# A change to a kernel

A Trainium2 kernel in Tile. Each change is traced through the code before it is run; then its result is given, and at the end why.

## The inputs

From the reference program:

~~~python
D_MODEL = 1024
BATCH = 1
SEQ = 128
DEPTH = 1
DEC_BATCH = 1
DEC_SEQ = 1024
PAST_LEN = 128
GRID_W = 64
POOL_GROUPS = 4
POOL_GROUP_WIDTH = 128
POOL_WIDTH = POOL_GROUPS * POOL_GROUP_WIDTH
POOL_WINDOWS = (2, 4, 8, 16)
LRU_WIDTH = D_MODEL
LRU_HEADS = 16
LRU_HEAD_DIM = LRU_WIDTH // LRU_HEADS
CONV_WIDTH = 4
CONV_LEFT = 2
LRU_C = 8.0
N_EXPERTS = 16
EXPERT_FF = 2048
CAPACITY_FACTOR = 2
N_MOD = 6
IN_WIDTH = POOL_WIDTH + LRU_WIDTH + 2 * D_MODEL
EPS = 1e-6
kernel_name = 'hybrid_pool_rglru_ecmoe_diffusion_step'
_drawn_inputs = setup_inputs
def setup_inputs(seed: int = 0) -> dict:
    key = jax.random.key(seed)
    ks = jax.random.split(key, 32)
    f32 = jnp.float32
    D, P, R, H, Dh, E, F = D_MODEL, POOL_WIDTH, LRU_WIDTH, LRU_HEADS, LRU_HEAD_DIM, N_EXPERTS, EXPERT_FF
    def nrm(k, shape, s):
        return jax.random.normal(k, shape, f32) * s
    a0 = jax.random.uniform(ks[19], (DEPTH, 2, R), f32, 0.9, 0.999)
    return {
        'x_prompt': nrm(ks[0], (BATCH, SEQ, D), 1.0),
        'x_sample': nrm(ks[1], (DEC_BATCH, DEC_SEQ, D), 1.0),
        'state_lru': nrm(ks[2], (DEC_BATCH, DEPTH, 2, R), 0.5),
        'c': nrm(ks[3], (DEC_BATCH, D), 1.0),
        'c_ctx': nrm(ks[4], (D,), 1.0),
        'norm1_g': 1.0 + nrm(ks[5], (DEPTH, D), 0.02),
        'norm2_g': 1.0 + nrm(ks[6], (DEPTH, D), 0.02),
        'final_g': 1.0 + nrm(ks[7], (D,), 0.02),
        'w_mod': nrm(ks[8], (DEPTH, D, N_MOD * D), 0.5 * D ** -0.5),
        'b_mod': nrm(ks[9], (DEPTH, N_MOD * D), 0.02),
        'w_in': nrm(ks[10], (DEPTH, D, IN_WIDTH), D ** -0.5),
        'pool_w': nrm(ks[11], (DEPTH, POOL_GROUPS, POOL_GROUP_WIDTH, POOL_GROUP_WIDTH), POOL_GROUP_WIDTH ** -0.5),
        'pool_scale': 1.0 + nrm(ks[12], (DEPTH, P), 0.02),
        'conv_w': nrm(ks[13], (DEPTH, CONV_WIDTH, R), CONV_WIDTH ** -0.5),
        'conv_b': nrm(ks[14], (DEPTH, R), 0.02),
        'lru_wr': nrm(ks[15], (DEPTH, 2, H, Dh, Dh), Dh ** -0.5),
        'lru_br': nrm(ks[16], (DEPTH, 2, R), 0.02),
        'lru_wi': nrm(ks[17], (DEPTH, 2, H, Dh, Dh), Dh ** -0.5),
        'lru_bi': nrm(ks[18], (DEPTH, 2, R), 0.02),
        'lru_lambda': jnp.log(a0) - jnp.log1p(-a0),
        'w_br_pool': nrm(ks[20], (DEPTH, P, D), P ** -0.5),
        'w_br_lru': nrm(ks[21], (DEPTH, R, D), R ** -0.5),
        'w_out': nrm(ks[22], (DEPTH, D, D), D ** -0.5),
        'router_w': nrm(ks[23], (DEPTH, D, E), D ** -0.5),
        'exp_w1': nrm(ks[24], (DEPTH, E, D, F), D ** -0.5),
        'exp_w3': nrm(ks[25], (DEPTH, E, D, F), D ** -0.5),
        'exp_w2': nrm(ks[26], (DEPTH, E, F, D), F ** -0.5),
    }
def setup_inputs(seed=0):
    import zlib
    import numpy as np
    out = dict(_drawn_inputs(seed))
    spreads = {}
    factors = {'state_lru': 6.698,
     'norm1_g': 3.91,
     'norm2_g': 8.0,
     'final_g': 7.812,
     'pool_scale': 8.0,
     'lru_br': 8.0,
     'lru_bi': 7.358,
     'conv_b': 3.486}
    for name, (base, spread) in spreads.items():
        noise = np.random.default_rng([zlib.crc32(name.encode()), seed]).standard_normal(out[name].shape)
        drawn = base * np.exp(spread * noise) if base else spread * noise
        out[name] = jnp.asarray(drawn.astype(out[name].dtype))
    for name, factor in factors.items():
        out[name] = (out[name] * factor).astype(out[name].dtype)
    return out
~~~

## The kernel

This version passes the check below. Parts that the changes do not touch are left out, as marked.

~~~python
from contextlib import ExitStack
import concourse.bass as bass
import concourse.tile as tile
from concourse import mybir
from concourse._compat import with_exitstack
from concourse.masks import make_identity
F32 = mybir.dt.float32
F32R = mybir.dt.float32r
BF16 = mybir.dt.bfloat16
I32 = mybir.dt.int32
U32 = mybir.dt.uint32
AF = mybir.ActivationFunctionType
OP = mybir.AluOpType
AX = mybir.AxisListType
PSUM = bass.MemoryType.PSUM
DRAM = bass.MemoryType.DRAM
P = 128
D = 1024
KD = D // P
SP = 128
SL = 1024
T = SP + SL
NT = T // P
CH = 384
NCH = T // CH
PW = 512
KP = PW // P
E = 16
# ... lines 29 to 32 left out
S = CAP + PCAP
EPS = 1e-6
LW = 1161
LT = 1158
LL = 130
GW = 64
WINDOWS = (2, 4, 8, 16)
@with_exitstack
def hybrid_step_kernel(ctx: ExitStack, tc: tile.TileContext, x_prompt, x_sample, state_lru, c, c_ctx,
                       norm1_g, norm2_g, final_g, w_mod, b_mod, w_in, pool_w, pool_scale, conv_w, conv_b,
                       lru_wr, lru_br, lru_wi, lru_bi, lru_lambda, w_br_pool, w_br_lru, w_out, router_w,
                       exp_w1, exp_w3, exp_w2, y_prompt, y_sample, new_state):
    nc = tc.nc
    V, A, G, PE, SY = nc.vector, nc.scalar, nc.gpsimd, nc.tensor, nc.sync
    def x_rows(i):
        return x_prompt[0] if i == 0 else x_sample[0, (i - 1) * P:i * P, :]
    const = ctx.enter_context(tc.tile_pool(name="const", bufs=1))
    dram = ctx.enter_context(tc.tile_pool(name="dram", bufs=1, space=DRAM))
    tpp = ctx.enter_context(tc.tile_pool(name="tpp", bufs=2, space=PSUM))
# ... lines 52 to 58 stand in the diff
    hn_d = dram.tile([T, D], F32, name="hn_d")
    x3_d = dram.tile([SL, D], F32, name="x3_d")
    wstk = ExitStack()
    wp = wstk.enter_context(tc.tile_pool(name="wp", bufs=3, side="right"))
    p1 = ExitStack()
    big = p1.enter_context(tc.tile_pool(name="big", bufs=1))
    pst = ExitStack()
    ini = pst.enter_context(tc.tile_pool(name="ini", bufs=1))
    par_a = ini.tile([P, P], F32, name="par_a")
    par_b = ini.tile([P, P], F32, name="par_b")
# ... lines 69 to 79 stand in the diff
    for nm, ap, n in (("state", state_lru, 16), ("bm", b_mod, 48), ("ps", pool_scale, 4)):
        IB[nm] = ofs
        A.dma_start(par_b[ofs:ofs + n], flat(ap, n))
        ofs += n
    n_b = ofs
    ident = const.tile([P, P], F32, name="ident")
    make_identity(nc, ident)
    col_a = const.tile([P, P], F32, name="col_a")
    col_b = const.tile([P, P], F32, name="col_b")
    tpa = tp_tile()
    PE.transpose(tpa[:, :n_a], par_a[:n_a], ident[:n_a, :n_a])
    A.copy(col_a[:, :n_a], tpa[:, :n_a])
    tpb = tp_tile()
    PE.transpose(tpb[:, :n_b], par_b[:n_b], ident[:n_b, :n_b])
    V.tensor_copy(col_b[:, :n_b], tpb[:, :n_b])
    def ca(nm, j):
        return col_a[:, IA[nm] + j:IA[nm] + j + 1]
    def cb(nm, j):
        return col_b[:, IB[nm] + j:IB[nm] + j + 1]
    sil = const.tile([P, 2, KD], F32, name="sil")
    A.activation(sil[:, 0, :], col_a[:, IA["ctx"]:IA["ctx"] + KD], AF.Silu)
# ... lines 101 to 103 left out
    cond = const.tile([P, KD, P], F32R, name="cond")
# ... lines 105 to 117 left out
    def softplus():
        A.activation(l_a, lamc, AF.Abs)
        A.activation(l_e, l_a, AF.Exp, scale=-1.0)
        V.tensor_scalar(l_z, l_e, 2.0, None, op0=OP.add)
        V.reciprocal(l_z, l_z)
        V.tensor_tensor(l_z, l_e, l_z, op=OP.mult)
        V.tensor_tensor(l_q, l_z, l_z, op=OP.mult)
        V.tensor_scalar(l_a, l_q, 1.0 / 17.0, 1.0 / 15.0, op0=OP.mult, op1=OP.add)
        for n in (13, 11, 9, 7, 5, 3, 1):
            V.tensor_tensor(l_a, l_a, l_q, op=OP.mult)
            V.tensor_scalar(l_a, l_a, 1.0 / n, None, op0=OP.add)
        V.tensor_tensor(l_a, l_a, l_z, op=OP.mult)
        V.tensor_scalar(l_e, lamc, -1.0, 0.0, op0=OP.mult, op1=OP.max)
        V.scalar_tensor_tensor(l_a, l_a, 2.0, l_e, op0=OP.mult, op1=OP.add)
        V.tensor_scalar(pk, l_a, 8.0, None, op0=OP.mult)
        V.tensor_scalar(nk, l_a, -8.0, None, op0=OP.mult)
    def rms(ss, tag, n):
        v = const.tile([P, n], F32, name=f"rv_{tag}")
        r = const.tile([P, n], F32, name=f"rr_{tag}")
        q = const.tile([P, n], F32, name=f"rq_{tag}")
        def go(s):
            V.tensor_scalar(v[:, s], ss[:, s], 1.0 / D, EPS, op0=OP.mult, op1=OP.add)
            A.activation(r[:, s], v[:, s], AF.Sqrt)
            V.reciprocal(q[:, s], r[:, s])
            V.tensor_tensor(q[:, s], q[:, s], v[:, s], op=OP.mult)
            V.tensor_tensor(q[:, s], q[:, s], r[:, s], op=OP.add)
            V.tensor_scalar(q[:, s], q[:, s], 0.5, None, op0=OP.mult)
            V.reciprocal(r[:, s], q[:, s])
# ... lines 146 to 152 stand in the diff
    ss2 = const.tile([P, NT], F32, name="ss2")
    ss3 = const.tile([P, NT], F32, name="ss3")
# ... lines 155 to 162 stand in the diff
        return acc.tile([P, 3, 512], F32, name="a3")
    def split(raw):
        hi = wp.tile([P, 1024], F32R, name="hi")
        lo = wp.tile([P, 1024], F32R, name="lo")
        sh = list(raw.shape[1:])
        h, l = hi, lo
        if len(sh) == 2:
            h = hi[:, :sh[0] * sh[1]].rearrange("p (a b) -> p a b", a=sh[0])
            l = lo[:, :sh[0] * sh[1]].rearrange("p (a b) -> p a b", a=sh[0])
        A.copy(h, raw)
        V.tensor_tensor(l, raw, h.bitcast(F32), op=OP.subtract)
        return h, l
    def raw_tile():
        return wp.tile([P, 1024], F32, name="raw", bufs=4)
    def mm3(out, whi, wlo, xhi, xlo, first, last):
        PE.matmul(out, whi, xhi, start=first, stop=False)
        PE.matmul(out, whi, xlo, start=False, stop=False)
        PE.matmul(out, wlo, xhi, start=False, stop=last)
    hn_hi = big.tile([P, KD, T], F32R, name="hn_hi", tag="H1")
    hn_lo = big.tile([P, KD, T], F32R, name="hn_lo", tag="H2")
# ... lines 183 to 281 stand in the diff
    for a, b in ((0, 2), (LL, LL + 2), (1156, LW)):
        G.memset(vpad[:, a:b], 0.0)
    graw = lp.tile([P, 4, P], F32, name="graw")
    G.memset(graw, 0.0)
    LR = {}
# ... lines 287 to 298 stand in the diff
            V.scalar_tensor_tensor(vc, vpad[:, o:o + LT], ca("cw", 8 * k + j), vc, op0=OP.mult, op1=OP.add)
        vhi = lp.tile([P, LT], F32R, name="vhi")
        vlo = lp.tile([P, LT], F32R, name="vlo")
        V.tensor_copy(vhi, vc)
        G.tensor_tensor(vlo, vc, vhi.bitcast(F32), op=OP.subtract)
        ghi = lp.tile([P, 4, P], F32R, name="ghi")
        glo = lp.tile([P, 4, P], F32R, name="glo")
        V.tensor_copy(ghi, graw)
        V.tensor_tensor(glo, graw, ghi.bitcast(F32), op=OP.subtract)
        if j + 1 < KD:
            load_gates(j + 1)
        LR[j] = (vc, vhi, vlo, ghi, glo)
    def gates(j):
        vc, vhi, vlo, ghi, glo = LR[j]
        gt = []
        for m in range(4):
            a3 = acc_tile()
            for ch in range(3):
                cs = slice(ch * 386, (ch + 1) * 386)
                mm3(a3[:, ch, :386], ghi[:, m, :], glo[:, m, :], vhi[:, cs], vlo[:, cs], True, True)
            r = lp.tile([P, LT], F32, name="gate", bufs=4)
            A.activation(r.rearrange("p (a b) -> p a b", a=3), a3[:, :, :386], AF.Sigmoid,
                         bias=ca("br" if m < 2 else "bi", 8 * (m % 2) + j))
            gt.append(r)
        tt = []
        for z in range(2):
            t = lp.tile([P, LT], F32, name="lt", bufs=2)
            A.activation(t, gt[z], AF.Tanh, scale=pk[:, 8 * z + j:8 * z + j + 1])
            tt.append(t)
        for z in range(2):
# ... lines 329 to 335 stand in the diff
            A.activation(tt[z], tt[z], AF.Sqrt)
            V.tensor_tensor(gt[2 + z], gt[2 + z], tt[z], op=OP.mult)
        for z in range(2):
            for n, (a, b) in enumerate(((0, SP), (LL, LL + SL))):
                init = 0.0 if n == 0 else cb("state", 8 * z + j)
                o, aa, uu = (t[:, a:b] for t in (tt[z], gt[z], gt[2 + z]))
                if z:
                    o, aa, uu = o[:, ::-1], aa[:, ::-1], uu[:, ::-1]
# ... lines 344 to 358 stand in the diff
        pp = pool_sb["pool"] = ppk.enter_context(tc.tile_pool(name="pp", bufs=1))
        pool_sb["pad"] = ppad = pp.tile([P, PADT], F32, name="ppad")
        G.memset(ppad, 0.0)
        pool_sb["icl"] = icl = pp.tile([P, 4, GW], F32, name="icl")
        pool_sb["icp"] = icp = pp.tile([P, 4, P], F32, name="icp")
        for g, w in enumerate(WINDOWS):
            for t, n in ((icl, GW), (icp, P)):
                G.memset(t[:, g, :], 1.0 / w)
                for q in range(w // 2):
# ... lines 368 to 375 stand in the diff
        V.tensor_tensor(pwl, pwr, pwh.bitcast(F32), op=OP.subtract)
    def pool_evac(g, a3):
        pp, ppad = pool_sb["pool"], pool_sb["pad"]
        lat = ppad[:, :PADL].rearrange("p (r c) -> p r c", c=80)[:, :, 8:8 + GW]
        pro = ppad[:, PADL + 8:PADL + 8 + SP]
        A.copy(pro, a3[:, 0, :SP])
        A.copy(lat[:, 0:4], a3[:, 0, SP:CH].rearrange("p (r c) -> p r c", c=GW))
        for q in range(2):
            A.copy(lat[:, 4 + 6 * q:10 + 6 * q], a3[:, 1 + q, :CH].rearrange("p (r c) -> p r c", c=GW))
        cur, a, b = ppad, 0, PADT
        bufs = [pp.tile([P, PADT], F32, name=f"pw{i}") for i in range(2)]
        for n in range(g + 1):
            nx = bufs[n % 2]
            l, r = (1, 0) if n == 0 else (1 << (n - 1), 1 << (n - 1))
            V.tensor_tensor(nx[:, a + l:b - r], cur[:, a:b - r - l], cur[:, a + l + r:b], op=OP.add)
            cur, a, b = nx, a + l, b - r
        pl = bufs[(g + 1) % 2][:, :T]
        cl = cur[:, :PADL].rearrange("p (r c) -> p r c", c=80)[:, :, 8:8 + GW]
        cp = cur[:, PADL + 8:PADL + 8 + SP]
        pll = pl[:, SP:].rearrange("p (r c) -> p r c", c=GW)
        icb = pool_sb["icl"][:, g, None, :].to_broadcast([P, 16, GW])
        V.tensor_tensor(pll, cl, icb, op=OP.mult)
# ... lines 398 to 407 stand in the diff
        a3 = acc_tile()
        for ch in range(NCH):
            cs = slice(ch * CH, (ch + 1) * CH)
            mm3(a3[:, ch, :CH], pool_sb["pwh"][:, g, :], pool_sb["pwl"][:, g, :], ph[:, cs], plo[:, cs], True, True)
# ... lines 412 to 425 stand in the diff
            hi, lo = w[h]
            for k in range(4):
# ... lines 428 to 436 stand in the diff
            V.scalar_tensor_tensor(modcol[:, 2 + z, :], modc[:, 2, z, :8], 1.0, col_a[:, IA["n2"]:IA["n2"] + KD],
                                   op0=OP.add, op1=OP.mult)
            V.tensor_copy(modcol[:, 4 + z, :], modc[:, 1, z, 8:])
# ... lines 440 to 551 stand in the diff
            A.copy(mg_hi[:, j, :], g)
# ... lines 553 to 564 stand in the diff
    wo_lo = big.tile([P, KD, D], F32R, name="wo_lo", tag="H1")
    wos = []
    for k in range(4):
        wos.append(raw_tile())
        SY.dma_start(wos[k], w_out[0, k * P:(k + 1) * P, :])
    for k in range(KD):
        for h in range(2):
            hs = slice(h * 512, (h + 1) * 512)
            A.copy(wo_hi[:, k, hs], wos[k][:, hs])
            (G if k % 4 == 3 else V).tensor_tensor(wo_lo[:, k, hs], wos[k][:, hs], wo_hi[:, k, hs].bitcast(F32),
                                                   op=OP.subtract)
# ... lines 576 to 589 stand in the diff
    def load_mrows(z):
        mrows[z] = (tk.tile([P, D], F32, name="s2r", bufs=1), tk.tile([P, D], F32, name="t2r", bufs=1))
        SY.dma_start(mrows[z][0], row(2 + z))
        SY.dma_start(mrows[z][1], row(4 + z))
    for z in range(2):
        SY.dma_start(g1r[z], row(z))
    load_mrows(0)
    x2s = {}
    def project(i, h):
# ... lines 599 to 605 stand in the diff
        for k in range(KD):
            mm3_t(ps, mg_hi[:, k, ts], mg_lo[:, k, ts], wo_hi[:, k, hs], wo_lo[:, k, hs], k == 0, k == KD - 1)
        tmp = tk.tile([P, 512], F32, name="tmp", bufs=1)
        V.tensor_tensor(tmp, ps, g1r[z][:, hs], op=OP.mult)
        V.tensor_tensor(x2s[i][:, hs], x2s[i][:, hs], tmp, op=OP.add)
    def mm3_t(out, xhi, xlo, whi, wlo, first, last):
        PE.matmul(out, xhi, whi, start=first, stop=False)
        PE.matmul(out, xlo, whi, start=False, stop=False)
        PE.matmul(out, xhi, wlo, start=False, stop=last)
    hns = {}
    def norm2(i):
        z = 1 if i else 0
        x2 = x2s[i]
        hn = tk.tile([P, D], F32, name="hn", bufs=2)
        A.activation(hn, x2, AF.Square, accum_out=ss2[:, i:i + 1])
        go2(slice(i, i + 1))
        V.scalar_tensor_tensor(hn, x2, rs2[:, i:i + 1], mrows[z][0], op0=OP.mult, op1=OP.mult)
        V.tensor_tensor(hn, hn, mrows[z][1], op=OP.add)
# ... lines 624 to 629 left out
    def router(i):
# ... lines 631 to 638 left out
        for k in range(KD):
            PE.matmul(t[:E, :P], rw[:, k, :], ht[:, k, :], start=k == 0, stop=k == KD - 1)
        lt = tk.tile([E, P], F32, name="lt2")
        A.copy(lt, t[:E, :P])
        t = tp_tile()
        PE.transpose(t[:, :E], lt, ident[:E, :E])
        A.copy(lg[:, i, :], t[:, :E])
    steps = [(0, 0), (1, 0)]
    for i in range(NT):
        steps.append((i, 1))
        if i + 2 < NT:
            steps.append((i + 2, 0))
    done = []
    for i, h in steps:
        project(i, h)
        if h == 1:
            if done:
                router(done.pop())
            norm2(i)
            done.append(i)
# ... lines 659 to 664 stand in the diff
    V.tensor_reduce(mx, lg, axis=AX.X, op=OP.max)
    V.tensor_tensor(lg, lg, mx[:, :, None].to_broadcast([P, NT, E]), op=OP.subtract)
    A.activation(lg, lg, AF.Exp)
    V.tensor_reduce(mx, lg, axis=AX.X, op=OP.add)
    V.reciprocal(mx, mx)
    V.tensor_tensor(lg, lg, mx[:, :, None].to_broadcast([P, NT, E]), op=OP.mult)
    for g in range(3):
        t = tp_tile()
        for q in range(3):
            PE.transpose(t[:E, q * P:(q + 1) * P], lg[:, 3 * g + q, :], ident)
        A.copy(aff[:, g * CH:(g + 1) * CH], t[:E, :CH])
    pval = sm.tile([E, PCAP], F32, name="pval")
    pidx = sm.tile([E, PCAP], U32, name="pidx")
    pixf = sm.tile([E, PCAP], F32, name="pixf")
    lval = sm.tile([E, CAP], F32, name="lval")
    lidx = sm.tile([E, CAP], U32, name="lidx")
    lixf = sm.tile([E, CAP], F32, name="lixf")
    def choose(a, val, idx, n):
        for r in range(n // 8):
            s = slice(8 * r, 8 * r + 8)
# ... lines 685 to 710 left out
    ep = pe.enter_context(tc.tile_pool(name="ep", bufs=1, reuse_waits="tile"))
# ... lines 712 to 725 left out
    RB, HB = 3, 6
    raw, hl = {}, {}
    def load_chunk(n):
        if n < NC:
            r = ep.tile([P, 4, 512], F32, name="raw", bufs=RB)
            SY.dma_start(r, chunks[n].rearrange("(k p) f -> p k f", p=P))
            raw[n] = r
    def split_chunk(n):
# ... lines 734 to 736 left out
        hi = ep.tile([P, 4, 512], F32R, name="hi", bufs=HB)
        lo = ep.tile([P, 4, 512], BF16, name="lo", bufs=HB)
# ... lines 739 to 743 left out
    def x_fetch(src, idx, tag="xg"):
        xg = ep.tile([P, D], F32, name="xg", tag=tag, bufs=2 if tag == "rows" else 1)
        G.indirect_dma_start(out=xg, out_offset=None, in_=src,
                             in_offset=bass.IndirectOffsetOnAxis(ap=idx, axis=0))
# ... lines 748 to 755 left out
    def x_cols(e, xg):
        if e % 8 == 0:
            pg = x_fetch(hn_d[:, :], pgi[:, e // 8:e // 8 + 1], "rows")
            xp = ep.tile([P, KD, P], F32, name="xp")
# ... lines 760 to 765 left out
        x2 = ep.tile([P, KD, 2 * S], F32R, name="x2", bufs=2)
# ... lines 767 to 772 left out
    G.iota(iot, pattern=[[1, P]], base=0, channel_multiplier=0, allow_small_or_imprecise_dtypes=True)
# ... lines 774 to 797 left out
        G.indirect_dma_start(out=x3_d[:, :], out_offset=bass.IndirectOffsetOnAxis(ap=lgi[:, e:e + 1], axis=0),
                             in_=rows, in_offset=None, compute_op=OP.add)
# ... lines 800 to 821 left out
    X = {0: x_cols(0, x_fetch(hn_d[:, :], lgn[:, 0:1]))}
# ... lines 823 to 826 left out
    for e in range(E):
        x2, xb = X.pop(e)
# ... lines 829 to 878 left out
    A.dma_start(fg, bass.AP(tensor=final_g.tensor, offset=final_g.offset, ap=[[0, P], [1, D]]))
# ... lines 880 to 883 left out
            x3 = ep.tile([P, 4, 512], F32, name="raw", bufs=RB).rearrange("p a b -> p (a b)")[:, :D]
            SY.dma_start(x3, x3_d[(i - 1) * P:i * P, :])
        o = ep.tile([P, D], F32, name="rows", bufs=2)
        A.activation(o, x3, AF.Square, accum_out=ss3[:, i:i + 1])
# ... lines 888 to 895 left out
def kernel(**inputs):
# ... lines 897 to 903 left out
    for name in _INS:
        a = _np.ascontiguousarray(inputs[name])
        arrays[f"in_{name}_dram"] = a
        args.append(nc.dram_tensor(f"in_{name}_dram", a.shape, _mybir.dt.from_np(a.dtype), kind="ExternalInput").ap())
    for i, (shape, dtype) in enumerate(_OUTS):
        dt = _mybir.dt.from_np(_np.dtype(dtype))
        args.append(nc.dram_tensor(f"out_{i}_dram", shape, dt, kind="ExternalOutput").ap())
# ... lines 911 to 914 left out
~~~

## The check

Each version is built for the chip and then run in the instruction-level simulator with its race detector on. The run must end, and the outputs must be finite and agree with the reference within bounds. A version can fail by a data race, a semaphore race, a deadlock, NaN or inf, wrong values, a read of memory that it has not written, or a refusal by the build. The simulator fills memory that was never written with NaN and refuses most reads of bytes that still belong to an earlier tile. Tile gives a tile its slot at its first write; tiles of one tag take their slots in the order in which the code first writes them, while other ready work may be reordered; a deadlock over slots is found when the kernel is built.

## Change 1, to the kernel above

~~~diff
--- before.py
+++ after.py
@@ -52,7 +52,8 @@
     ctx.enter_context(tc.manual_schedule())
     def tp_tile():
         return tpp.tile([P, 512], F32, name="tp")
-    y_d = dram.tile([KD, P, T], F32, name="y_d")
+    yh_d = dram.tile([KD, P, T], F32R, name="yh_d")
+    yl_d = dram.tile([KD, P, T], F32R, name="yl_d")
     m_d = dram.tile([KD, P, T], F32, name="m_d")
     g2_d = dram.tile([KD, P, T], F32, name="g2_d")
     rows_d = dram.tile([8, D], F32, name="rows_d")
@@ -69,11 +70,11 @@
     def flat(ap, n):
         return bass.AP(tensor=ap.tensor, offset=ap.offset, ap=[[P, n], [1, P]])
     IA, ofs = {}, 0
-    for q, (nm, ap, n) in enumerate((("c", c, 8), ("ctx", c_ctx, 8), ("n1", norm1_g, 8), ("n2", norm2_g, 8),
+    for nm, ap, n in (("c", c, 8), ("ctx", c_ctx, 8), ("n1", norm1_g, 8), ("n2", norm2_g, 8),
                                      ("cw", conv_w, 32), ("cb", conv_b, 8), ("br", lru_br, 16),
-                                     ("bi", lru_bi, 16), ("lam", lru_lambda, 16))):
+                                     ("bi", lru_bi, 16), ("lam", lru_lambda, 16)):
         IA[nm] = ofs
-        (A if q % 2 else SY).dma_start(par_a[ofs:ofs + n], flat(ap, n))
+        A.dma_start(par_a[ofs:ofs + n], flat(ap, n))
         ofs += n
     n_a = ofs
     IB, ofs = {}, 0
@@ -146,7 +147,6 @@
         return r, go
     modc = const.tile([P, 3, 2, 16], F32, name="modc")
     s1 = const.tile([P, 2, KD], F32, name="s1")
-    s2c = const.tile([P, 2, KD], F32, name="s2c")
     modcol = const.tile([P, 8, KD], F32, name="modcol")
     st_c = const.tile([P, 2, KD], F32, name="st_c")
     ss1 = const.tile([P, NT], F32, name="ss1")
@@ -155,8 +155,6 @@
     rs1, go1 = rms(ss1, "a", NT)
     rs2, go2 = rms(ss2, "b", NT)
     rs3, go3 = rms(ss3, "c", NT)
-    rw = const.tile([P, KD, E], F32, name="rw")
-    lg = const.tile([P, NT, E], F32, name="lg")
     pa = ExitStack()
     acc = pa.enter_context(tc.tile_pool(name="acc", bufs=2, space=PSUM))
     def acc_tile():
@@ -183,99 +181,149 @@
     wm = w_mod[0]
     pmod = ExitStack()
     mrp = pmod.enter_context(tc.tile_pool(name="mrp", bufs=1, side="right"))
-    mrow = mrp.tile([4, 2048], F32, name="mrow")
-    mflat = mrp.tile([64, P], F32, name="mflat")
-    def mod_cols(g):
-        for r in range(4):
-            SY.dma_start(mflat[r * 16:(r + 1) * 16], mrow[r:r + 1].rearrange("o (a b) -> o a b", a=16))
+    def mod_cols(g, a0, na, mrow):
         t = tp_tile()
-        PE.transpose(t[:, :64], mflat, ident[:64, :64])
-        lo = const.tile([P, 32], F32, name=f"mlo{g}")
-        A.copy(lo, t[:, 32:64])
-        V.tensor_tensor(lo, t[:, :32], lo, op=OP.add)
-        for z in range(2):
-            V.tensor_tensor(modc[:, g, z, :], lo[:, z * 16:(z + 1) * 16],
-                            col_b[:, IB["bm"] + g * 16:IB["bm"] + (g + 1) * 16], op=OP.add)
-    with ExitStack() as p0:
-        xp = p0.enter_context(tc.tile_pool(name="xp", bufs=4))
-        xtp = p0.enter_context(tc.tile_pool(name="xtp", bufs=1))
-        xt = xtp.tile([P, KD, T], F32, name="xt")
-        xts = {}
-        def load_x(i):
-            xi = xp.tile([P, D], F32, name="xi")
-            SY.dma_start(xi, x_rows(i))
-            xts[i] = xi
-        wraw = {}
-        def load_wm(q):
-            r = raw_tile()
-            SY.dma_start(r, wm[(q // 2) * P:(q // 2 + 1) * P, (q % 2) * 1024:(q % 2 + 1) * 1024])
-            wraw[q] = r
-        for i in range(4):
-            load_x(i)
-        for q in range(4):
-            load_wm(q)
-        junk = xtp.tile([P, D], F32, name="junk")
-        for i in range(NT):
-            A.activation(junk, xts[i], AF.Square, accum_out=ss1[:, i:i + 1])
-            go1(slice(i, i + 1))
-            V.tensor_scalar(xts[i], xts[i], rs1[:, i:i + 1], None, op0=OP.mult)
+        for a in range(na):
+            PE.transpose(t[:, 4 * a:4 * a + 4], mrow[:, a * P:(a + 1) * P], ident[:4, :4])
+        tv = t[:, :4 * na].rearrange("p (a r) -> p a r", r=4)
+        bm = col_b[:, IB["bm"] + g * 16 + a0:IB["bm"] + g * 16 + a0 + na]
+        mtmp = mrp.tile([P, na, 2], F32, name="mtmp", bufs=2)
+        V.tensor_tensor(mtmp, tv[:, :, 0:2], bm[:, :, None].to_broadcast([P, na, 2]), op=OP.add)
+        V.tensor_tensor(modc[:, g, :, a0:a0 + na].rearrange("p z a -> p a z"), tv[:, :, 2:4], mtmp, op=OP.add)
+    seq = []
+    for j in range(8):
+        seq += [("v", j), ("g2", j)]
+    seq += [("g1", 0)] + [("p", j) for j in range(4)] + [("g1", 1), ("bp", 0), ("bp", 1)]
+    for j in range(2, 8):
+        seq += [("g1", j), ("bp", j)]
+    seq += [("bl", j) for j in range(8)]
+    full = []
+    n = 0
+    for jb in seq:
+        if jb[0] != "v" and jb[0] != "g2" and n < 16:
+            full.append(("m", n))
+            n += 1
+        full.append(jb)
+    seq = [("v", 0), ("v", 1), ("g2", 0), ("g2", 1)] + full[4:]
+    first = {"v": 512, "p": 0, "g1": 1536, "g2": 2560, "bp": 0, "bl": 0}
+    need = []
+    for i, (kind, j) in enumerate(seq):
+        if kind == "m":
             for h in range(2):
-                t = tp_tile()
-                for k in range(4):
-                    PE.transpose(t[:, k * P:(k + 1) * P], xts[i][:, (4 * h + k) * P:(4 * h + k + 1) * P], ident)
-                dst = xt[:, 4 * h:4 * h + 4, i * P:(i + 1) * P]
-                src = t.rearrange("p (a b) -> p a b", a=4)
-                if h:
-                    V.tensor_copy(dst, src)
-                else:
-                    A.copy(dst, src)
-            if i + 4 < NT:
-                load_x(i + 4)
-        mp = [acc_tile(), acc_tile()]
+                need.append((i, wm[h * 512:(h + 1) * 512, 2048 + j * 256:2048 + (j + 1) * 256], 4, 256, h))
+        else:
+            w = w_br_pool[0] if kind == "bp" else w_br_lru[0] if kind == "bl" else w_in[0]
+            c0 = first[kind] + j * P
+            need.append((i, w[:, c0:c0 + P], KP if kind == "bp" else KD, P, 0))
+    raws, spl = {}, {}
+    issued = [0]
+    def issue(n):
+        while issued[0] < min(n, len(need)):
+            i, w, kt, nc_, h = need[issued[0]]
+            v = raw_tile()[:, :kt * nc_].rearrange("p (k f) -> p k f", k=kt)
+            SY.dma_start(v, w.rearrange("(k p) f -> p k f", p=P))
+            raws[i, h] = v
+            issued[0] += 1
+    def do_split(i):
+        if seq[i][0] == "m":
+            spl[seq[i]] = [split(raws.pop((i, h))) for h in range(2)]
+        else:
+            spl[seq[i]] = split(raws.pop((i, 0)))
+    def dense_chunk(a3, w, kt, xh, xl, ch):
+        hi, lo = w
+        cs = slice(ch * CH, (ch + 1) * CH)
+        for k in range(kt):
+            mm3(a3[:, ch, :CH], hi[:, k, :], lo[:, k, :], xh[:, k, cs], xl[:, k, cs], k == 0, k == kt - 1)
+    def dense(w, kt, xh, xl):
+        a3 = acc_tile()
+        for ch in range(NCH):
+            dense_chunk(a3, w, kt, xh, xl, ch)
+        return a3
+    p0 = ExitStack()
+    xsp = p0.enter_context(tc.tile_pool(name="xsp", bufs=1))
+    xs = xsp.tile([P, NT, D], F32, name="xs")
+    junk = xsp.tile([P, D], F32, name="junk")
+    wraw = []
+    def load_wm(q):
+        r = xsp.tile([P, 1024], F32, name="wraw", bufs=7)
+        SY.dma_start(r, wm[(q // 2) * P:(q // 2 + 1) * P, (q % 2) * 1024:(q % 2 + 1) * 1024])
+        wraw.append(r)
+    def load_x(i):
+        SY.dma_start(xs[:, i, :], x_rows(i))
+    for q in range(7):
+        load_wm(q)
+    mp = [acc_tile(), acc_tile()]
+    for q in range(2 * KD):
+        k, h = divmod(q, 2)
+        hi, lo = split(wraw[q])
+        if q + 7 < 2 * KD:
+            load_wm(q + 7)
+        for n in range(2):
+            ch = 2 * h + n
+            o = mp[ch // 3][:, ch % 3, :]
+            PE.matmul(o, cond[:, k, :], hi[:, n * 512:(n + 1) * 512], start=k == 0, stop=False)
+            PE.matmul(o, cond[:, k, :], lo[:, n * 512:(n + 1) * 512], start=False, stop=k == KD - 1)
+        if q == 9:
+            for i in range(3):
+                load_x(i)
+            issue(2)
+            for i in range(3, NT):
+                load_x(i)
+    def norm1(g):
+        gs = slice(3 * g, 3 * g + 3)
+        for i in range(3 * g, 3 * g + 3):
+            A.activation(junk, xs[:, i, :], AF.Square, accum_out=ss1[:, i:i + 1])
+        go1(gs)
+        for i in range(3 * g, 3 * g + 3):
+            V.tensor_scalar(xs[:, i, :], xs[:, i, :], rs1[:, i:i + 1], None, op0=OP.mult)
+    def hn_chunk(ch):
+        cs = slice(ch * CH, (ch + 1) * CH)
         for k in range(KD):
-            for h in range(2):
-                hi, lo = split(wraw[2 * k + h])
-                if 2 * k + h + 4 < 2 * KD:
-                    load_wm(2 * k + h + 4)
-                for n in range(2):
-                    ch = 2 * h + n
-                    o = mp[ch // 3][:, ch % 3, :]
-                    PE.matmul(o, cond[:, k, :], hi[:, n * 512:(n + 1) * 512], start=k == 0, stop=False)
-                    PE.matmul(o, cond[:, k, :], lo[:, n * 512:(n + 1) * 512], start=False, stop=k == KD - 1)
-        A.copy(mrow[:, :1536].rearrange("p (a b) -> p a b", a=3), mp[0][:4])
-        V.tensor_copy(mrow[:, 1536:], mp[1][:4, 0, :])
-        mod_cols(0)
-        softplus()
-        for z in range(2):
-            V.scalar_tensor_tensor(s1[:, z, :], modc[:, 0, z, 8:], 1.0, col_a[:, IA["n1"]:IA["n1"] + KD],
-                                   op0=OP.add, op1=OP.mult)
-        for ch in range(NCH):
-            cs = slice(ch * CH, (ch + 1) * CH)
-            for k in range(KD):
-                segs = [(0, SP, 0), (SP, CH, 1)] if ch == 0 else [(ch * CH, (ch + 1) * CH, 1)]
-                for a, b, z in segs:
-                    V.tensor_scalar(xt[:, k, a:b], xt[:, k, a:b], s1[:, z, k:k + 1], modc[:, 0, z, k:k + 1],
-                                    op0=OP.mult, op1=OP.add)
-                A.copy(hn_hi[:, k, cs], xt[:, k, cs])
-                (G if k % 3 == 2 else V).tensor_tensor(hn_lo[:, k, cs], xt[:, k, cs],
-                                                       hn_hi[:, k, cs].bitcast(F32), op=OP.subtract)
+            t = tp_tile()
+            for q in range(3):
+                PE.transpose(t[:, q * P:(q + 1) * P], xs[:, 3 * ch + q, k * P:(k + 1) * P], ident)
+            f = xsp.tile([P, CH], F32, name="hf", bufs=3)
+            for a, b, z in ([(0, SP, 0), (SP, CH, 1)] if ch == 0 else [(0, CH, 1)]):
+                sc, bi = s1[:, z, k:k + 1], modc[:, 0, z, k:k + 1]
+                A.activation(hn_hi[:, k, ch * CH + a:ch * CH + b], t[:, a:b], AF.Identity, bias=bi, scale=sc)
+                V.tensor_scalar(f[:, a:b], t[:, a:b], sc, bi, op0=OP.mult, op1=OP.add)
+            (G if k % 3 == 2 else V).tensor_tensor(hn_lo[:, k, cs], f, hn_hi[:, k, cs].bitcast(F32), op=OP.subtract)
+    mrow = xsp.tile([4, 2048], F32, name="mrow")
+    for n in range(4):
+        src = mp[n // 3][:4, n % 3, :]
+        if n % 2:
+            V.tensor_copy(mrow[:, n * 512:(n + 1) * 512], src)
+        else:
+            A.copy(mrow[:, n * 512:(n + 1) * 512], src)
+    mod_cols(0, 0, 16, mrow)
+    for z in range(2):
+        V.scalar_tensor_tensor(s1[:, z, :], modc[:, 0, z, 8:], 1.0, col_a[:, IA["n1"]:IA["n1"] + KD],
+                               op0=OP.add, op1=OP.mult)
+    norm1(0)
+    do_split(0)
+    do_split(1)
+    hn_chunk(0)
+    norm1(1)
+    va = [acc_tile(), acc_tile()]
+    def dense_v(j, ch):
+        dense_chunk(va[j], spl["v", j], KD, hn_hi, hn_lo, ch)
+    dense_v(0, 0)
+    hn_chunk(1)
+    norm1(2)
+    dense_v(1, 0)
+    dense_v(0, 1)
+    hn_chunk(2)
+    issue(5)
+    dense_v(1, 1)
+    dense_v(0, 2)
+    dense_v(1, 2)
+    spl.pop(("v", 0))
+    spl.pop(("v", 1))
+    softplus()
+    p0.close()
     pst.close()
-    win = w_in[0]
-    sw = {}
-    def load_cols(w, kt, c0, n, key):
-        r = raw_tile()
-        v = r[:, :kt * n].rearrange("p (k f) -> p k f", k=kt)
-        SY.dma_start(v, w[:, c0:c0 + n].rearrange("(k p) f -> p k f", p=P))
-        sw[key] = v
-    units = []
-    for j in range(8):
-        units.append(("v", j, 512 + j * P))
-    for j in range(4):
-        units.append(("p", j, j * P))
-    for j in range(8):
-        units.append(("g1", j, 1536 + j * P))
-    for j in range(8):
-        units.append(("g2", j, 2560 + j * P))
+    psg = ExitStack()
+    sgp = psg.enter_context(tc.tile_pool(name="sgp", bufs=3))
     lw = ExitStack()
     lp = lw.enter_context(tc.tile_pool(name="lp", bufs=1))
     vpad = lp.tile([P, LW], F32, name="vpad")
@@ -287,12 +335,13 @@
     def load_gates(j):
         for m, w in enumerate((lru_wr, lru_wi)):
             for h in range(2):
-                SY.dma_start(graw[h * 64:(h + 1) * 64, 2 * m:2 * m + 2, h * 64:(h + 1) * 64],
+                G.dma_start(graw[h * 64:(h + 1) * 64, 2 * m:2 * m + 2, h * 64:(h + 1) * 64],
                              w[0, :, 2 * j + h].rearrange("z d e -> d z e"))
-    def conv(j, a3):
+    def v_evac(a3):
         A.copy(vpad[:, 2:2 + SP], a3[:, 0, :SP])
         A.copy(vpad[:, 132:132 + 256], a3[:, 0, SP:CH])
         A.copy(vpad[:, 388:388 + 768].rearrange("p (a b) -> p a b", a=2), a3[:, 1:3, :CH])
+    def conv(j):
         vc = lp.tile([P, LT], F32, name="vc", bufs=2)
         V.tensor_scalar(vc, vpad[:, 2:2 + LT], ca("cw", 16 + j), ca("cb", j), op0=OP.mult, op1=OP.add)
         for k, o in ((0, 0), (1, 1), (3, 3)):
@@ -329,7 +378,7 @@
             A.activation(gt[z], gt[z], AF.Exp, scale=nk[:, 8 * z + j:8 * z + j + 1])
             G.tensor_tensor(gt[2 + z], gt[2 + z], vc, op=OP.mult)
         for z in range(2):
-            q = lp.tile([P, LT], F32, name="lq")
+            q = lp.tile([P, LT], F32, name="lq", bufs=1)
             G.tensor_tensor(q, gt[z], gt[z], op=OP.mult)
             V.scalar_tensor_tensor(tt[z], q, 1.0, tt[z], op0=OP.add, op1=OP.mult)
         for z in range(2):
@@ -344,15 +393,23 @@
                 V.tensor_tensor_scan(o, aa, uu, init, op0=OP.mult, op1=OP.add)
         V.tensor_copy(st_c[:, 0, j:j + 1], tt[0][:, SP - 1:SP])
         V.tensor_copy(st_c[:, 1, j:j + 1], tt[1][:, 0:1])
+        yh = lp.tile([P, T], F32R, name="yh", tag="lq", bufs=1)
+        yl = lp.tile([P, T], F32R, name="yl", tag="gate", bufs=4)
         for a, b, o in ((0, SP, 0), (LL, LL + SL, SP)):
+            n = b - a
             V.tensor_tensor(tt[0][:, a:b], tt[0][:, a:b], tt[1][:, a:b], op=OP.add)
-            SY.dma_start(y_d[j, :, o:o + b - a], tt[0][:, a:b])
+            V.tensor_copy(yh[:, o:o + n], tt[0][:, a:b])
+            G.tensor_tensor(yl[:, o:o + n], tt[0][:, a:b], yh[:, o:o + n].bitcast(F32), op=OP.subtract)
+        G.dma_start(yh_d[j], yh)
+        G.dma_start(yl_d[j], yl)
     ppk = ExitStack()
+    pdp = ExitStack()
+    pyh = ExitStack()
     PADL = 16 * 80
     PADT = PADL + 144
     pool_sb = {}
     def pool_setup():
-        dp = p1.enter_context(tc.tile_pool(name="dp", bufs=1))
+        dp = pdp.enter_context(tc.tile_pool(name="dp", bufs=1))
         pool_sb["dp"] = dp
         yp = dp.tile([P, 2, KP, T], F32R, name="yp", tag="D")
         pool_sb["yh"], pool_sb["yl"] = yp[:, 0], yp[:, 1]
@@ -368,8 +425,8 @@
                     G.memset(t[:, g, q:q + 1], 1.0 / (q + w // 2))
                 for q in range(n - w // 2 + 1, n):
                     G.memset(t[:, g, q:q + 1], 1.0 / (n - q + w // 2))
-        pwr = pp.tile([P, 4, P], F32, name="pwr")
-        SY.dma_start(pwr, pool_w[0].rearrange("g c d -> c g d"))
+        pwr = pp.tile([P, 4, P], F32, name="pwr", tag="ph")
+        G.dma_start(pwr, pool_w[0].rearrange("g c d -> c g d"))
         pool_sb["pwh"] = pwh = pp.tile([P, 4, P], F32R, name="pwh")
         pool_sb["pwl"] = pwl = pp.tile([P, 4, P], F32R, name="pwl")
         V.tensor_copy(pwh, pwr)
@@ -398,10 +455,10 @@
         V.tensor_tensor(pll, pll, lat, op=OP.subtract)
         V.tensor_tensor(pl[:, :SP], cp, pool_sb["icp"][:, g, :], op=OP.mult)
         V.tensor_tensor(pl[:, :SP], pl[:, :SP], pro, op=OP.subtract)
-        ph = pp.tile([P, T], F32R, name="ph")
+        ph = pp.tile([P, T], F32R, name="ph", tag="ph")
         plo = pp.tile([P, T], F32R, name="plo")
         V.tensor_copy(ph, pl)
-        G.tensor_tensor(plo, pl, ph.bitcast(F32), op=OP.subtract)
+        V.tensor_tensor(plo, pl, ph.bitcast(F32), op=OP.subtract)
         pool_sb[g] = (pl, ph, plo)
     def pool_mm(g):
         pl, ph, plo = pool_sb[g]
@@ -412,14 +469,6 @@
         A.activation(pl.rearrange("p (a b) -> p a b", a=3), a3[:, :, :CH], AF.Copy, scale=cb("ps", g))
         V.tensor_copy(pool_sb["yh"][:, g, :], pl)
         G.tensor_tensor(pool_sb["yl"][:, g, :], pl, pool_sb["yh"][:, g, :].bitcast(F32), op=OP.subtract)
-    def dense(w, kt, xh, xl):
-        hi, lo = w
-        a3 = acc_tile()
-        for ch in range(NCH):
-            cs = slice(ch * CH, (ch + 1) * CH)
-            for k in range(kt):
-                mm3(a3[:, ch, :CH], hi[:, k, :], lo[:, k, :], xh[:, k, cs], xl[:, k, cs], k == 0, k == kt - 1)
-        return a3
     def mod_block(q, w):
         t = tp_tile()
         for h in range(2):
@@ -428,9 +477,9 @@
                 kk = 4 * h + k
                 PE.matmul(t[:, :256], cond[:, kk, :], hi[:, k, :], start=kk == 0, stop=False)
                 PE.matmul(t[:, :256], cond[:, kk, :], lo[:, k, :], start=False, stop=kk == KD - 1)
-        A.copy(mrow[:, (q % 8) * 256:(q % 8 + 1) * 256], t[:4, :256])
-        if q % 8 == 7:
-            mod_cols(1 + q // 8)
+        mrow = mrp.tile([4, 256], F32, name="mrow", bufs=2)
+        A.copy(mrow, t[:4, :256])
+        return lambda: mod_cols(1 + q // 8, 2 * (q % 8), 2, mrow)
     def mod_rows():
         for z in range(2):
             V.tensor_copy(modcol[:, z, :], modc[:, 1, z, :8])
@@ -440,112 +489,95 @@
             V.tensor_copy(modcol[:, 6 + z, :], modc[:, 2, z, 8:])
         t = tp_tile()
         PE.transpose(t[:64, :P], modcol.rearrange("p a b -> p (a b)"), ident)
-        mr = mrp.tile([64, P], F32, name="mr")
+        mr = mrp.tile([64, P], F32, name="mr", bufs=1)
         A.copy(mr, t[:64, :P])
         SY.dma_start(rows_d.rearrange("r (j q) -> (r j) q", q=P), mr)
-    seq = [("v", j) for j in range(8)] + [("p", j) for j in range(4)]
-    for j in range(8):
-        seq += [("g1", j), ("bp", j)]
-    seq += [("g2", j) for j in range(8)] + [("bl", j) for j in range(8)]
-    full = []
-    n = 0
-    for i, jb in enumerate(seq):
-        full.append(jb)
-        if i >= 8 and n < 16:
-            full.append(("m", n))
-            n += 1
-    seq = full
-    first = {"v": 512, "p": 0, "g1": 1536, "g2": 2560, "bp": 0, "bl": 0}
-    need = []
-    for i, (kind, j) in enumerate(seq):
-        if kind == "m":
-            for h in range(2):
-                need.append((i, wm[h * 512:(h + 1) * 512, 2048 + j * 256:2048 + (j + 1) * 256], 4, 256, h))
-        else:
-            w = w_br_pool[0] if kind == "bp" else w_br_lru[0] if kind == "bl" else w_in[0]
-            c0 = first[kind] + j * P
-            need.append((i, w[:, c0:c0 + P], KP if kind == "bp" else KD, P, 0))
-    raws, spl = {}, {}
-    issued = [0]
-    def issue(n):
-        while issued[0] < min(n, len(need)):
-            i, w, kt, nc_, h = need[issued[0]]
-            v = raw_tile()[:, :kt * nc_].rearrange("p (k f) -> p k f", k=kt)
-            SY.dma_start(v, w.rearrange("(k p) f -> p k f", p=P))
-            raws[i, h] = v
-            issued[0] += 1
-    def do_split(i):
-        if seq[i][0] == "m":
-            spl[seq[i]] = [split(raws.pop((i, h))) for h in range(2)]
-        else:
-            spl[seq[i]] = split(raws.pop((i, 0)))
     def gate_evac(a3):
-        g = pool_sb["sg"].tile([P, T], F32, name="sg", bufs=3)
+        g = sgp.tile([P, T], F32, name="sg")
         A.activation(g.rearrange("p (a b) -> p a b", a=3), a3[:, :, :CH], AF.Sigmoid)
         return g
     g1s = {}
-    psg = ExitStack()
     late = []
     load_gates(0)
-    issue(3)
-    do_split(0)
-    for i, (kind, j) in enumerate(seq):
-        issue(sum(1 for q in need if q[0] <= i + 1))
+    v_evac(va[0])
+    for j in range(2):
+        do_split(2 + j)
+        conv(j)
+        a3 = dense(spl.pop(("g2", j)), KD, hn_hi, hn_lo)
+        A.dma_start(g2_d[j], gate_evac(a3))
+        if j == 0:
+            v_evac(va[1])
+        gates(j)
+    for i in range(4, len(seq)):
+        kind, j = seq[i]
+        issue(sum(1 for q in need if q[0] <= i))
+        if i == 4:
+            do_split(i)
         if i + 1 < len(seq):
+            issue(sum(1 for q in need if q[0] <= i + 1))
             do_split(i + 1)
-        issue(sum(1 for q in need if q[0] <= i + 1) + 4)
+        issue(sum(1 for q in need if q[0] <= i + 1) + 3)
         if kind == "bl" and j == 0:
-            pool_sb["yhp"] = psg.enter_context(tc.tile_pool(name="yhp", bufs=1, reuse_waits="tile"))
-            y_hi = pool_sb["yhp"].tile([P, KD, T], F32R, name="y_hi")
             y_lo = big.tile([P, KD, T], F32R, name="y_lo", tag="H1")
-            for k in range(KD):
-                yt = pool_sb["sg"].tile([P, T], F32, name="sg", bufs=3)
-                SY.dma_start(yt, y_d[k])
-                A.copy(y_hi[:, k, :], yt)
-                (G if k % 3 == 2 else V).tensor_tensor(y_lo[:, k, :], yt, y_hi[:, k, :].bitcast(F32), op=OP.subtract)
+            for ch in range(NCH):
+                cs = slice(ch * CH, (ch + 1) * CH)
+                G.dma_start(y_lo[:, :, cs], yl_d[:, :, cs].rearrange("k p t -> p k t"))
             mg_hi = pool_sb["dp"].tile([P, KD, T], F32R, name="mg_hi", tag="D")
             mg_lo = big.tile([P, KD, T], F32R, name="mg_lo", tag="H2")
         if kind == "m":
-            mod_block(j, spl.pop((kind, j)))
+            late.append(mod_block(j, spl.pop((kind, j))))
             if j == 15:
-                mod_rows()
-                pmod.close()
+                late.append(mod_rows)
             continue
         w = spl.pop((kind, j))
         if kind == "bp":
             a3 = dense(w, KP, pool_sb["yh"], pool_sb["yl"])
         elif kind == "bl":
-            a3 = dense(w, KD, y_hi, y_lo)
+            a3 = acc_tile()
+            hi, lo = w
+            for ch in range(NCH):
+                cs = slice(ch * CH, (ch + 1) * CH)
+                for k in range(KD):
+                    PE.matmul(a3[:, ch, :CH], hi[:, k, :], y_hi[:, k, cs], start=k == 0, stop=False)
+                    PE.matmul(a3[:, ch, :CH], lo[:, k, :], y_hi[:, k, cs], start=False, stop=False)
+            for ch in range(NCH):
+                cs = slice(ch * CH, (ch + 1) * CH)
+                for k in range(KD):
+                    PE.matmul(a3[:, ch, :CH], hi[:, k, :], y_lo[:, k, cs], start=False, stop=k == KD - 1)
         else:
             a3 = dense(w, KD, hn_hi, hn_lo)
         for f in late:
             f()
         late = []
         if kind == "v":
-            conv(j, a3)
-            late = [lambda j=j: gates(j)]
+            v_evac(a3)
+            conv(j)
         elif kind == "p":
             if j == 0:
                 lw.close()
                 pool_setup()
             pool_evac(j, a3)
-            late = [lambda j=j: pool_mm(j)]
+            late.append(lambda j=j: pool_mm(j))
         elif kind == "g1":
-            if j == 0:
+            g1s[j] = gate_evac(a3)
+            if j == 3:
                 ppk.close()
-                pool_sb["sg"] = psg.enter_context(tc.tile_pool(name="sgp", bufs=3))
-            g1s[j] = gate_evac(a3)
+                yhp = pyh.enter_context(tc.tile_pool(name="yhp", bufs=1, reuse_waits="tile"))
+                y_hi = yhp.tile([P, KD, T], F32R, name="y_hi")
+                for k in range(KD):
+                    G.dma_start(y_hi[:, k, :], yh_d[k])
         elif kind == "g2":
-            SY.dma_start(g2_d[j], gate_evac(a3))
+            A.dma_start(g2_d[j], gate_evac(a3))
+            gates(j)
         elif kind == "bp":
             gv = g1s[j].rearrange("p (a b) -> p a b", a=3)
             V.tensor_tensor(gv, gv, a3[:, :, :CH], op=OP.mult)
-            SY.dma_start(m_d[j], g1s.pop(j))
+            G.dma_start(m_d[j], g1s.pop(j))
         else:
-            g = pool_sb["sg"].tile([P, T], F32, name="sg", bufs=3)
-            m = pool_sb["sg"].tile([P, T], F32, name="sg", bufs=3)
-            SY.dma_start(g, g2_d[j])
-            SY.dma_start(m, m_d[j])
+            g = sgp.tile([P, T], F32, name="sg")
+            m = sgp.tile([P, T], F32, name="sg")
+            G.dma_start(g, g2_d[j])
+            G.dma_start(m, m_d[j])
             gv = g.rearrange("p (a b) -> p a b", a=3)
             V.tensor_tensor(gv, gv, a3[:, :, :CH], op=OP.mult)
             V.tensor_tensor(g, g, m, op=OP.add)
@@ -553,12 +585,12 @@
             V.tensor_tensor(mg_lo[:, j, :], g, mg_hi[:, j, :].bitcast(F32), op=OP.subtract)
     t = tp_tile()
     PE.transpose(t[:16, :P], st_c.rearrange("p a b -> p (a b)"), ident)
-    sto = pool_sb["sg"].tile([P, T], F32, name="sg", bufs=3)[:16, :P]
+    sto = sgp.tile([P, T], F32, name="sg")[:16, :P]
     A.copy(sto, t[:16, :P])
     SY.dma_start(new_state.rearrange("a b z (j q) -> (a b z j) q", q=P), sto)
-    psg.close()
+    pyh.close()
     pa.close()
-    wop = p1.enter_context(tc.tile_pool(name="wop", bufs=1, reuse_waits="tile"))
+    wop = pyh.enter_context(tc.tile_pool(name="wop", bufs=1, reuse_waits="tile"))
     pw = ExitStack()
     acc2 = pw.enter_context(tc.tile_pool(name="acc2", bufs=6, space=PSUM))
     wo_hi = wop.tile([P, KD, D], F32R, name="wo_hi")
@@ -576,14 +608,17 @@
         if k + 4 < KD:
             wos.append(raw_tile())
             SY.dma_start(wos[k + 4], w_out[0, (k + 4) * P:(k + 5) * P, :])
+    pmod.close()
     wstk.close()
     route = ctx.enter_context(tc.tile_pool(name="route", bufs=1, side="right"))
     x2p = route.tile([P, D], F32, name="x2p")
+    lg = route.tile([P, NT, E], F32, name="lg")
     aff = route.tile([E, T], F32, name="aff")
     ptk = ExitStack()
     tk = ptk.enter_context(tc.tile_pool(name="tk", bufs=2, side="right", reuse_waits="tile"))
     def row(r):
         return bass.AP(tensor=rows_d.tensor, offset=rows_d.offset + r * D, ap=[[0, P], [1, D]])
+    rw = tk.tile([P, KD, E], F32, name="rw", bufs=1)
     SY.dma_start(rw, router_w[0].rearrange("(k p) e -> p k e", p=P))
     g1r = [tk.tile([P, D], F32, name=f"g1r{z}", bufs=1) for z in range(2)]
     mrows = {}
@@ -599,7 +634,7 @@
         z = 1 if i else 0
         hs = slice(h * 512, (h + 1) * 512)
         if h == 0:
-            x2s[i] = x2p if i == 0 else tk.tile([P, D], F32, name="x2", bufs=4)
+            x2s[i] = x2p if i == 0 else sgp.tile([P, T], F32, name="sg")[:, :D]
             SY.dma_start(x2s[i], x_rows(i))
         ps = acc2.tile([P, 512], F32, name="a2")
         ts = slice(i * P, (i + 1) * P)
@@ -659,6 +694,9 @@
     router(done.pop())
     ptk.close()
     pw.close()
+    pyh.close()
+    pdp.close()
+    psg.close()
     p1.close()
     sm = ctx.enter_context(tc.tile_pool(name="sm", bufs=1, side="right"))
     mx = sm.tile([P, NT], F32, name="mx")
~~~

### Trace

1. The diff in order, facts only.
   - `y_d` becomes `yh_d`/`yl_d`, F32R in DRAM.
   - The parameter loads into `par_a` all issue from A.
   - `s2c`, `rw` and `lg` leave `const`. `rw` goes to `tk`, `lg` to `route`.
   - `mod_cols` uses 4-row transposes and an `mtmp` tile; `mrow` becomes per-block.
   - `seq` is rebuilt, with v and g2 first. `need`, `issue` and `do_split` move up.
   - The norm1 phase uses `xs`, `wraw` (7 slots), `hf` and `junk` in `xsp`. Dense v0 and v1 interleave with `hn_chunk`.
   - `sgp` opens under `lp`; `load_gates` moves to G.
   - `yh` takes tag `lq` and `yl` takes tag `gate`; `pwr` and `ph` share tag `ph`.
   - `y_hi` and `y_lo` load through G, and bl runs in two passes.
   - `x2s` takes `sg` slots. `dp`, `yhp` and `wop` move to new stacks, and `pmod` closes later.

2. `mod_cols` layout. The old code put row r, block a at column 16r+a, and added rows 2,3 to rows 0,1. The new transposes write `t[:, 4*a:4*a+4]`, so `tv[:, a, r]` is row r. `tv[:, :, 0:2]` plus bias gives `mtmp`, and `tv[:, :, 2:4]` is added into `modc` viewed as p a z. For g=0, a covers 0 to 15. For block q=15, g=2 and a0=14, columns 14 and 15. Each V operation has one PSUM input. Same values.

3. Initial PSUM. `mp` holds both 3-bank `acc` slots. `mrow` reads mp[0] channels 0, 1, 2 and mp[1] channel 0, exactly the four written chunks. `va` is first written in `dense_v`, after those reads in program order. The six calls are (0,0), (1,0), (0,1), (1,1), (0,2), (1,2), each after its `hn_chunk`. Both `va` tiles are complete before `v_evac`. `acc` takes 6 banks and `tpp` 2, 8 in all.

4. Does `hn_chunk` collide on its bank? A and V both read `t`. The Trainium skill's PSUM page makes simultaneous reads by two engines of one bank and quadrant an error. Both accesses are to one Tile tensor, whose same-bank pairs on two engines are serialised. For ch 0, segments 0:128 and 128:384 fill both `hf` and `hn_hi`; otherwise 0:384 does.

5. Loads and splits. `issue(2)` brings v0 and v1; `issue(5)` adds g2 0, g2 1 and v2. The fifth raw tile reuses slot 0, whose split came earlier. At i=4 the split of item 4, then item 5, leaves nothing pending, and `issue(6+3)` puts three in flight, under 4 slots. With an m item next, its two halves are already among those three. `hi`/`lo` have 3 slots: an m takes 2 and its dense neighbour 1. From g1 0 on, m and dense alternate until n=16, so m never neighbours m. No slot cycle.

6. `full[4:]` drops v0, g2 0, v1, g2 1, and the replacement restores all four. Eight m items precede g1 0, p0–p3, g1 1, bp0, bp1; eight more precede g1/bp for j=2 to 5. m15 is followed by bp5, whose late list runs `mod_cols` then `mod_rows`. All `modc` columns are written first.

7. Preloop. `v_evac(va[0])`, then conv(0), then g2 0 takes the slot of va[0]. `v_evac(va[1])` precedes `gates(0)`, which needs a free slot. `softplus()` precedes the first use of `pk`.

8. Shared tags. In gates, `lq` goes q0, q1, yh; each predecessor's readers precede the next write. `yl` is the fifth `gate` tile and takes gt[0]'s slot, last read by the scans. The next head's q waits for the `yh` DMA, already issued on G. `yh` covers 0:128 and 128:1152, all of T. `pwr` is read by the two V operations before `ph` is first written in `pool_evac(0)`. `pool_mm(j)` runs from late before `pool_evac(j+1)`.

9. Are the F32R DMAs legal? The Trainium skill's DMA page says an F32R destination always casts, and casts need GpSimd. `yh_d`, `yl_d`, `y_hi` and `y_lo` are all moved by `G.dma_start`. A and SY move only F32. The DRAM tiles are tracked, so the loads wait for the stores of all eight j. That closes the dtype question and the write-then-read together.

10. Lifetimes at bl. `y_lo` takes H1 after g1 7, the last reader of `hn_hi`; `mg_lo` takes H2 likewise. `mg_hi` takes tag D after bp7. `y_hi` is loaded at g1 3, after pool_mm(3) ran at g1 1 and `ppk` closed. bl opens three banks with `start=k == 0`, each group in its own 2 KiB bank, then finishes each with `hi`×`y_lo`. No group clears another's bits.

11. Pool stacks. Left: big, ini, xsp; xsp and ini close; then sgp, lp; lp closes; dp, pp; pp closes; yhp closes, wop opens; then wop, dp, sgp, big close. Right: wp, mrp closed in reverse. Order holds.

12. Does SBUF fit? With `y_hi` live: big 73728, sgp 13824, dp 36864, yhp 36864, wp 40960, mrp 256+2048+512=2816; sum 205056. Visible `const`: 1536 (ident, cols), 4096 (cond), 64 (sil), 384, 64, 256, 64, 192 and 576, sum 7232. Six 16-column softplus tiles, if they sit in `const`, would add 384. Total about 212672 against about 212,800 (some 208 KiB). The declarations around lines 101–117 are left out, so this margin cannot be closed exactly. The xsp phase is at least 82432+1024+73728+40960+2816+7616=208576. The pool phase is sgp 13824, dp 36864, pp 33472, about 209280. Both are lower.

13. `x2s` in three `sg` slots: at project(3,0), tile 1 has passed norm2(1), so only 2 and 3 are live. `rw` loads before router(0), and `lg` lives in `route` past `ptk.close()`. In tk, dropping four 4096-byte x2 tiles outweighs sgp staying open. For g1/bp, at most g1 0 and g1 1 are held at once.

14. Forecast. No race, stale read or cycle follows from the printed lines. The riskiest new access is the `y_hi`/`y_lo` reload of F32R data; `G.dma_start` on both sides and tracked DRAM tiles close it. The remaining exposure is the SBUF peak of step 12, about 160 bytes under the limit with unseen constants. The printed sums fit, so a pass is expected.

Verdict before the run: it passes the check (chance of passing: 75 in 100).

### Result

The version passed the check.

## Why change 1 passed

A near version deadlocked:

~~~text
DeadlockException: Deadlock detected!
Tile raw_1190 (needed by I-1191, InstDMACopy from kernel.py::224) is waiting for a slot of tag 'raw' (without tag= or offset=, a tile's tag is its name) of pool 'wp' (bufs=4); all of that tag's slots are held by raw_1182, raw_1188, raw_694, raw_696.
Tile a3_911 (needed by I-912, InstMatmult from kernel.py::176) is waiting for a slot of tag 'a3' (without tag= or offset=, a tile's tag is its name) of pool 'acc' (bufs=2); all of that tag's slots are held by a3_478, a3_838.
If the tiles on a line above must be live at the same time, raise bufs= for their tag or give some of them another tag.
  line 947, in kernel: with _tile.TileContext(nc) as tc:
~~~

From that version to this one:

~~~diff
--- before.py
+++ after.py
@@ -500,11 +500,13 @@
     late = []
     load_gates(0)
+    v_evac(va[0])
     for j in range(2):
         do_split(2 + j)
-        v_evac(va[j])
         conv(j)
         a3 = dense(spl.pop(("g2", j)), KD, hn_hi, hn_lo)
+        A.dma_start(g2_d[j], gate_evac(a3))
+        if j == 0:
+            v_evac(va[1])
         gates(j)
-        A.dma_start(g2_d[j], gate_evac(a3))
     for i in range(4, len(seq)):
         kind, j = seq[i]
~~~

The tightest place is the two slots of `acc`. After the norm1 phase `va = [acc_tile(), acc_tile()]` holds both. In this version `v_evac(va[0])` frees one for the g2 0 `dense`. Then `gate_evac(a3)` reads that result, and `v_evac(va[1])` reads the other tile. Only afterwards does `gates(0)` call `acc_tile()`, so its first matmul waits only on reads already placed ahead of it.

The near version ran `gates(j)` at j=0 with both tiles still unread. `va[1]` was read only by `v_evac(va[j])` on the next trip, and the g2 result only by `gate_evac(a3)` after `gates(j)`. The message shows this: `a3_911` waits while `a3_478` and `a3_838` hold both slots of tag `a3`. They are likely `va[1]` and the g2 0 result, with `a3_911` the first tile of `gates(0)`. The `raw_1190` line is likely a follow-on, since splits that free `raw` slots sit behind the blocked work.

The deciding rule comes from the message and the stated slot behaviour. A tile needs a free slot of its tag, and under `tc.manual_schedule()` a reader placed on its engine behind work that needs the blocked writer cannot free one. Restoring only one of the two early evacuations was not run.

On a chip. No chip run of this version is shown, and a pass in the simulator leaves that open.

The trace in hindsight. The forecast was right. Step 7 decided it: it placed "`v_evac(va[1])` precedes `gates(0)`", which gives `gates(0)` a slot. It did not name the early `gate_evac(a3)`, another line that differs. Step 12 rested on left-out declarations around the softplus tiles. Its sums recount to 205056, 212672, 208576 and 209280 bytes, and the clean build settles that the peak fits. The run also settles the slot doubts of steps 5 and 13 as far as the build and simulator go.

To carry over. When evacuations and accumulator users are reordered around a two-slot PSUM tag, list which tiles are unread at each new `acc_tile()` first write, and check that at least one slot's last reader stands earlier in the code.
